# Gated block: spectral convolution, bidirectional RWKV recurrence, mixture of experts

A Trainium2 kernel in Tile, and a series of changes to it. Each change is traced through the code, then its result is given.

The kernel normalises and modulates the tokens into hT, projects them, and runs a convolution through a spectrum in the hy section. It then runs a bidirectional chunked recurrence over six units (two groups, three batches of chunks) in stages pieces, scores, inverses, levels, values and steps, whose operations a Plan records and then issues. Ring buffers from turns and buf carry a unit's operands from stage to stage, and the count passed to buf says how many units can be alive at once. DRAM tiles such as h_d, g_d, u_d and y_d carry results from one section to the next, after which a merge and sixteen routed experts follow. Tile orders everything by tracked accesses, and a pool that opens where an earlier one closed waits for the earlier tiles to be released.

## The inputs

The reference program's inputs, by name, type and shape:

~~~text
x: float32 [1, 512, 1024]
c: float32 [1, 1024]
ctx: float32 [1, 256, 1024]
c_ctx: float32 [1024]
mod_w: float32 [1, 1024, 6144]
mod_b: float32 [1, 6144]
norm1_pre: float32 [1, 1024]
norm1_post: float32 [1, 1024]
norm2_pre: float32 [1, 1024]
norm2_post: float32 [1, 1024]
w_in: float32 [1, 1024, 5376]
hy_conv_w: float32 [1, 3, 1536]
hy_conv_b: float32 [1, 1536]
hy_ffn_w1: float32 [1, 33, 64]
hy_ffn_b1: float32 [1, 64]
hy_ffn_w2: float32 [1, 64, 64]
hy_ffn_b2: float32 [1, 64]
hy_ffn_w3: float32 [1, 64, 1024]
hy_freq: float32 [1, 64]
hy_bias: float32 [1, 512]
hy_proj: float32 [1, 512, 1024]
rw_mu: float32 [1, 2, 1792]
rw_w0: float32 [1, 2, 512]
rw_w_up: float32 [1, 2, 64, 512]
rw_a0: float32 [1, 2, 512]
rw_a_up: float32 [1, 2, 64, 512]
rw_g_up: float32 [1, 128, 512]
rw_k_k: float32 [1, 512]
rw_k_a: float32 [1, 512]
rw_r_k: float32 [1, 8, 64]
rw_ln_g: float32 [1, 512]
rw_ln_b: float32 [1, 512]
rw_proj: float32 [1, 512, 1024]
w_out: float32 [1, 1024, 1024]
router_w: float32 [1, 1024, 16]
exp_w1: float32 [1, 16, 1024, 2048]
exp_w3: float32 [1, 16, 1024, 2048]
exp_w2: float32 [1, 16, 2048, 1024]
~~~

## The kernel

This version passes the check below. Parts that the changes do not touch are left out, as marked.

~~~python
import math
from contextlib import ExitStack
import numpy as np
import concourse.bass as bass
import concourse.tile as tile
from concourse import mybir
F32 = mybir.dt.float32
F32R = mybir.dt.float32r
BF16 = mybir.dt.bfloat16
AF = mybir.ActivationFunctionType
ALU = mybir.AluOpType
AX = mybir.AxisListType
PSUM = bass.MemoryType.PSUM
P = 128
D = 1024
T = 512
CT = 256
S = T + CT
HYW = 512
HY = 1536
RW = 1792
NE = 16
CAP = 64
DF = 2048
KD = D // P
C = 64
NCH = S // C
NCC = CT // C
BASE = 16
NM0 = 4
NST = 1
MLAG = 1
NW0 = 16
NWM = (0, 8, 0, 0, 0, 0, 0, 0)
HB = (0, 1) * 4
PJO = ((1, 0), (0, 1))
HPB = 300
NPW = 256
NRAW = 2
NW3 = 2
NGT = 5
EWS = ((0,), (0,), (0,))
NMW, NW2, NWH = 2, 5, 3
FW = 72 + 64 + 2 * HYW
DECAY = -math.exp(-0.5) / 2.0
EPS = 1e-6
EPS_LN = 64e-5
NMS, NAR, NBK, NUV, NBT = (3, 2), 3, 1, 2, 2
WORDS = {"k3": 3 * T}
TWO = {"w1": 2, "ta": 2, "gs": 2}
ROWS = [("c", 8), ("c_ctx", 8), ("norm1_pre", 8), ("rw_mu", 28), ("rw_w0", 8), ("rw_a0", 8), ("rw_k_k", 4),
        ("rw_k_a", 4), ("rw_r_k", 4), ("rw_ln_g", 4), ("rw_ln_b", 4), ("hy_bias", 4), ("norm2_pre", 8),
        ("hy_conv_w", 36), ("hy_conv_b", 12), ("mod_b", 48)]
ROWSPLIT = 12
def row_places():
    at, place, t = 0, {}, 0
    for n, (name, k) in enumerate(ROWS):
        if n == ROWSPLIT:
            t, at = 1, 0
        place[name] = (t, at, k)
        at += k
    return place
PLACE = row_places()
def tables():
# ... lines 65 to 75 left out
    def off(b, rows, cols):
        return (rows // (2 * b) == cols // (2 * b)) & (rows // b % 2 == 0) & (cols // b % 2 == 1)
# ... lines 78 to 89 left out
    kc["cmask"] = cm
    at, where, parts = 0, {}, []
    for n, a in kc.items():
        where[n] = (at, a.shape[1])
        at += a.shape[1]
        parts.append(a)
    kcon = np.concatenate(parts, 1).astype(f)
# ... lines 97 to 115 left out
WHERE, TABLES = tables()
# ... lines 117 to 139 left out
class Plan:
    def __init__(self, nc):
        self.on, self.ops, self.open, self.nc = False, [], None, nc
        self.last = {}
    def engine(self, name):
        real, plan = getattr(self.nc, name), self
        class Proxy:
            def __getattr__(self, what):
                f = getattr(real, what)
                if not plan.on:
                    return f
                return lambda *a, **k: plan.add(name, what, f, a, k)
        return Proxy()
    def cut(self):
        self.open = None
    @staticmethod
    def region(ap):
        lo, hi = 0, 0
        for s, n in list(ap.ap)[1:]:
            lo, hi = lo + min(0, s * (n - 1)), hi + max(0, s * (n - 1))
        if str(ap.space).endswith(bass.MemoryType.DRAM):
            return ap.tensor.name, 0, 1, 0, 1 << 40, True
        w, n = ap.ap[0]
        p, f = ap.offset // w, ap.offset % w
        return ap.tensor.name, p, p + n, f + lo, f + hi + 1, False
# ... lines 165 to 218 left out
            def after(j, full):
                if j != i:
                    o["pred"][j] = o["pred"].get(j, False) or full
# ... lines 222 to 278 left out
def program(nc, tc, I, out, dbg=None):
    ctx = ExitStack()
    plan = Plan(nc)
    V, G, A, TE, SY = (plan.engine(e) for e in ("vector", "gpsimd", "scalar", "tensor", "sync"))
    cut = plan.cut
    def dump(name, ap):
        if dbg and name in dbg:
            SY.dma_start(out=dbg[name], in_=ap)
    def mm(*a, **k):
        return TE.matmul(*a, **k)
    def act(out, in_, func, bias=0.0, scale=1.0, accum=None):
        kw = {} if accum is None else {"accum_out": accum}
        if func == AF.Copy:
            return A.activation(out, in_, func, scale=scale, **kw)
        return A.activation(out, in_, func, bias=bias, scale=scale, **kw)
    def tt(e, out, a, b, op):
        e.tensor_tensor(out, a, b, op=op)
    def stt(out, a, s, b, op0, op1):
        V.scalar_tensor_tensor(out, a, s, b, op0=op0, op1=op1)
    def ts(e, out, a, s1, s2=None, op0=ALU.mult, op1=None):
        kw = {} if op1 is None else {"op1": op1}
        e.tensor_scalar(out, a, s1, s2, op0=op0, **kw)
    def parts(hi, lo, raw, e=V):
        act(hi, raw, AF.Copy)
        tt(e, lo, raw, hi, ALU.subtract)
    cp = ctx.enter_context(tc.tile_pool(name="const", bufs=1))
    raws = ctx.enter_context(tc.tile_pool(name="raw", bufs=NRAW))
    zl = cp.tile([P, P], BF16, name="zl")
    V.memset(zl, 0.0)
    def raw_tile(name):
        return raws.tile([P, 1024], F32, tag="raw", name=name)
    kcon = cp.tile([P, TABLES["k_con"].shape[1]], F32, name="kcon")
    def K(name, n=None):
        a, w = WHERE[name]
        return kcon[:, a:a + w]
    ident = K("ident")
    def transpose(out, in_, n=P):
        TE.transpose(out, in_, ident[0:n, 0:n])
    cols = cp.tile([P, 2, P], F32, name="cols")
    def col(name, i=0, n=1):
        t, a, k = PLACE[name]
        return cols[:, t, a + i:a + i + n]
    mcol = cp.tile([P, 4, KD, 2], F32, name="mcol")
    modA = cp.tile([P, 2, KD, 2], F32, name="modA")
    par = cp.tile([P, 64], F32, name="par")
    hinv = cp.tile([P, 4], F32, name="hinv")
    m_d = tc.dram_tile([2, D], F32, name="m_d")
    g_d = tc.dram_tile([16, P, T], F32, name="g_d")
    h_d = tc.dram_tile([2, P, KD, T // 2], F32, name="h_d")
    vt_d = tc.dram_tile([4, S, P], F32, name="vt_d")
    u_d = tc.dram_tile([4, P, T], F32, name="u_d")
    y_d = tc.dram_tile([4, P, T], F32, name="y_d")
    rings = {}
    def turns(key, make, n):
        r = rings.setdefault(key, [[], 0])
        if len(r[0]) < n:
            r[0].append(make(f"{key}_{len(r[0])}"))
        r[1] += 1
        return r[0][(r[1] - 1) % n]
    cz_d = tc.dram_tile([12, P, S], F32, name="cz_d")
    k3_d = tc.dram_tile([4, P, 3, S], F32, name="k3_d")
    w_in = I["w_in"]
    with ExitStack() as t1:
        ps = t1.enter_context(tc.tile_pool(name="ps", bufs=1, space=PSUM))
        def bank(tag, bufs, name):
            return ps.tile([P, 512], F32, tag=tag, bufs=bufs, name=name)
        def pmm(name):
            return bank("mm", 1, name)
        def pfl(name):
            return bank("fl", 1, name)
        def pump(n, bk, after):
            zw = zl.rearrange("p (a b) -> p a b", a=1).to_broadcast([P, NPW // P, P])
            with tc.issue_after(after.ins) if after else ExitStack():
                for _ in range(n):
                    mm(bk[:, 256:256 + NPW].rearrange("p (a b) -> p a b", b=P), zl, zw, start=True, stop=True)
        turn = [0]
        def pxx(name):
            turn[0] += 1
            return (pmm, pfl, lambda n: bank("sc", 2, n), lambda n: bank("st", 2, n), lambda n: bank("sc", 2, n),
                    lambda n: bank("st", 2, n))[turn[0] % 6](name)
        tw = t1.enter_context(ExitStack())
        tp = tw.enter_context(tc.tile_pool(name="t1", bufs=1))
        we = t1.enter_context(ExitStack())
        wp = we.enter_context(tc.tile_pool(name="wp", bufs=1, side="right"))
        def columns(o, name, hp):
            w = raw_tile(f"w_{name}").rearrange("p (k f) -> p k f", k=KD)
            SY.dma_start(out=w, in_=w_in[o // P])
            h = wp.tile([P, KD, P], F32R, tag="wh", bufs=NWH, name=f"wh_{name}")
            l = wp.tile([P, KD, P], F32R, tag="wl", bufs=NWH, name=f"wl_{name}")
            parts(h, l, w)
            return h, l
        filler = [raw_tile]
        def project(pt, w, src):
            n = src[0].shape[2]
            for k in range(KD):
                mm(pt[:, :n], w[0][:, k, :], src[0][:, k, :], start=k == 0, stop=False)
            for i, j in PJO:
                for k in range(KD):
                    last = mm(pt[:, :n], w[i][:, k, :], src[j][:, k, :], start=False, stop=(i, j) == PJO[1] and k == KD - 1)
            return last
        def taps(dst, pt, n, before, centre, after, bias=0.0):
            act(dst, pt[:, :n], AF.Identity, bias=bias, scale=centre)
            stt(dst[:, 1:n], pt[:, 0:n - 1], before, dst[:, 1:n], ALU.mult, ALU.add)
            stt(dst[:, 0:n - 1], pt[:, 1:n], after, dst[:, 0:n - 1], ALU.mult, ALU.add)
        def rw_col(pt, dst, w, m, src):
            last = project(pt, w, src)
            taps(dst, pt, src[0].shape[2], col("rw_mu", m), par[:, m:m + 1], col("rw_mu", 14 + m))
            return last
        early_w, stage = [], []
        sc = tp.tile([P, KD, 32], F32, name="sc")
        sg = tp.tile([P, T], F32, name="sg")
        lw = tp.tile([P, S], F32, name="lw")
        def mod_tiles(n):
            ws = []
            for kh in range(2):
                if early_w:
                    pool, tag = early_w[0]
                    size = 2048 if tag in ("hca", "hcb") else 4096
                    if not stage:
                        t_ = pool.tile([P, size], F32, tag=tag, name=f"mw{n}{kh}")
# ... lines 399 to 408 left out
        def mod_both(n, v, ws):
# ... lines 410 to 415 left out
            mp = ep.tile([P, 256], F32, tag="mp", bufs=2, name=f"mp{n}")
# ... lines 417 to 423 left out
        def mod_sum(n):
            ws = mod_tiles(n)
            for k in range(4):
                act(ws[k], ws[k], AF.Copy, scale=sc[:, k, 0:1])
                stt(ws[k], ws[k + 4], sc[:, k + 4, 0:1], ws[k], ALU.mult, ALU.add)
            for k in range(2):
                tt(G, ws[k], ws[k], ws[k + 2], ALU.add)
            acc = pc_.tile([P, 256], F32, tag="acc", bufs=MLAG + 1, name=f"acc{n}")
            tt(G, acc, ws[0], ws[1], ALU.add)
            return acc
        def mod_columns(n, v, acc):
            pc = bank("lv", 1, f"pc{n}")
            for i in range(2):
                mm(pc[:, i:i + 1], acc[:, i * P:(i + 1) * P], K("ones"), start=True, stop=True)
            o = (n % 4) * 2
            tt(V, mcol[:, v, o:o + 2, 0], pc[:, 0:2], col("mod_b", 2 * n, 2), ALU.add)
        def mod_row(n, i, acc):
            b = tp.tile([1, 256], F32, tag="mb", name=f"mb{n}")
            SY.dma_start(out=b, in_=I["mod_b"][0:1, n * 256:(n + 1) * 256])
            pc = bank("lv", 1, f"pc{n}")
            mm(pc[0:1, 0:256], K("ones"), acc, start=True, stop=True)
            tt(V, b, pc[0:1, 0:256], b, ALU.add)
            SY.dma_start(out=m_d[i:i + 1, (n % 4) * 256:(n % 4 + 1) * 256], in_=b)
        p1 = t1.enter_context(ExitStack())
        pc_ = p1.enter_context(tc.tile_pool(name="pc", bufs=1))
        with ExitStack() as e1:
            ep = e1.enter_context(tc.tile_pool(name="early", bufs=1))
            early_w += [(pc_, t_) for t_ in ("ha", "hb", "hca", "hcb", "Hs")]
            kt = ep.tile([P, T + HYW + 4], F32, name="kt")
            fw = ep.tile([64, FW], F32, name="fw")
            A.dma_start(out=cols, in_=I["cols"])
            A.dma_start(out=fw, in_=I["filt"])
            A.dma_start(out=kt[:33, 0:T], in_=I["k_t"][:33, 0:T])
            A.dma_start(out=kt[:, T:], in_=I["k_t"][:, T:])
            xt = ep.tile([P, 6, D], F32, name="xt")
            MORD = (0, 4, 1, 5, 2, 6, 3, 7)
# ... lines 460 to 469 left out
            f1 = pc_.tile([P, 4, HYW], F32, tag="RR", name="f1")
            fs_ = pc_.tile([P, 4, HYW], F32, tag="II", name="fs_")
            th = ep.tile([P, 16], F32, name="th")
            cc = col("c", 0, 16)
            G.memset(sc, 0.0)
            act(th[:, 0:16], cc, AF.Tanh, scale=0.5)
            stt(th[:, 0:16], th[:, 0:16], 1.0, cc, ALU.add, ALU.mult)
            ts(V, sc[:, :, 0], th[:, 0:8], 0.5)
            ts(V, sc[:, :, 1], th[:, 8:16], 0.5)
            for n in range(4):
                act(fs_[:, n, :], kt[:, T:T + HYW], AF.Exp, scale=kt[:, T + HYW + n:T + HYW + n + 1])
            mu0, mu1 = col("rw_mu", 0, 14), col("rw_mu", 14, 14)
            tt(V, par[:, 0:14], mu0, mu1, ALU.add)
# ... lines 483 to 489 left out
            rk = col("rw_r_k", 0, 4)
            tt(V, par[:, 46:50], ka, rk, ALU.mult)
            stt(par[:, 50:54], rk, 2.0, par[:, 46:50], ALU.mult, ALU.subtract)
            ts(V, par[:, 46:50], par[:, 46:50], 0.5)
            V.memset(par[:, 54:55], EPS)
            V.memset(par[:, 55:56], EPS_LN)
            hT = [pc_.tile([P, KD, T], F32R, tag=f"h{t_}", name=f"h{t_}") for t_ in "ab"]
            hTc = [pc_.tile([P, KD, CT], F32R, tag=f"hc{t_}", name=f"hc{t_}") for t_ in "ab"]
            ss = ep.tile([P, 8], F32, name="ss")
            junk = ep.tile([P, D], BF16, name="junk")
            for n in range(6):
                act(junk, xt[:, n, :], AF.Square, accum=ss[:, n:n + 1])
                if n not in (3, 5):
                    continue
                r = slice(0, 4) if n == 3 else slice(4, 6)
                act(ss[:, r], ss[:, r], AF.Sqrt, bias=par[:, 54:55], scale=1.0 / D)
                V.reciprocal(ss[:, r], ss[:, r])
                for m in range(r.start, r.stop):
# ... lines 508 to 514 left out
            for k in range(KD):
                ph = bank("st", 2, f"ph{k}")
                for n in range(4):
                    transpose(ph[:, n * P:(n + 1) * P], xt[:, n, k * P:(k + 1) * P])
                act(hT[0][:, k, :], ph, AF.Identity, bias=mcol[:, 0, k, 0:1], scale=modA[:, 0, k, 0:1])
                hraw = ep.tile([P, T], F32, tag="hraw", bufs=3, name=f"hraw{k}")
                ts(V, hraw, ph, modA[:, 0, k, 0:1], mcol[:, 0, k, 0:1], ALU.mult, ALU.add)
                tt((V, G)[HB[k]], hT[1][:, k, :], hraw, hT[0][:, k, :], ALU.subtract)
                SY.dma_start(out=h_d[:, :, k].rearrange("h p t -> p h t"), in_=hraw.rearrange("p (h t) -> p h t", h=2))
            for k in range(KD):
                pc = bank("st", 2, f"phc{k}")
                for n in range(2):
                    transpose(pc[:, n * P:(n + 1) * P], xt[:, 4 + n, k * P:(k + 1) * P])
                hc = ep.tile([P, CT], F32, tag="hc", bufs=2, name=f"hc{k}")
                ts(V, hc, pc[:, :CT], modA[:, 0, k, 1:2], mcol[:, 0, k, 1:2], ALU.mult, ALU.add)
                parts(hTc[0][:, k, :], hTc[1][:, k, :], hc, G)
            if dbg and "hT" in dbg:
                for k in range(KD):
                    dd = ep.tile([P, T], F32, tag="fv", name=f"dd{k}")
                    tt(V, dd, hT[0][:, k, :], hT[1][:, k, :], ALU.add)
                    SY.dma_start(out=dbg["hT"][:, k, :], in_=dd)
            hid = kt[:33, 0:T]
            wgt = fw[:33, 0:64]
            MAGIC = 1.5 * 2.0 ** 23
# ... lines 539 to 541 left out
            for lay in range(2):
                pf = pmm(f"pf{lay}")
                mm(pf[:64, :], wgt, hid, start=True, stop=True)
                v = ep.tile([64, T], F32, tag="ab", bufs=2, name=f"fv{lay}")
                kk_ = ep.tile([64, T], F32, tag="f0", bufs=2, name=f"fk{lay}")
# ... lines 547 to 552 left out
                hid = ep.tile([64, T], F32, tag="fh", bufs=2, name=f"fh{lay}")
                act(hid, v, AF.Sin)
                wgt = fw[:, 72:136]
            asum = pc_.tile([P, HYW], F32, tag="asum", name="asum")
            for n in range(4):
                f0 = ep.tile([P, HYW], F32, tag="f0", bufs=2, name=f"f0{n}")
                for half, f in ((0, f0), (1, f1[:, n, :])):
                    pf = bank("sc", 2, f"pw{n}{half}")
                    mm(pf, hid[:, n * P:(n + 1) * P], fw[:, 136 + half * HYW:136 + (half + 1) * HYW], start=True, stop=True)
                    tt(V, f, pf, fs_[:, n, :], ALU.mult)
                    if n == 0 and half == 1:
                        V.memset(f1[0:1, 0, :], 0.0)
                    if n == 0 and half == 0:
                        act(asum, f, AF.Abs)
                    else:
                        ab = ep.tile([P, HYW], F32, tag="ab", bufs=2, name=f"ab{n}{half}")
                        act(ab, f, AF.Abs)
                        tt(G, asum, asum, ab, ALU.add)
                tt(V, fs_[:, n, :], f0, f1[:, n, :], ALU.add)
                tt(V, f1[:, n, :], f0, f1[:, n, :], ALU.subtract)
        with ExitStack() as e3:
            hp = e3.enter_context(tc.tile_pool(name="hy", bufs=1))
            u = hp.tile([P, 8, T], F32, name="u")
            filler[0] = lambda name: hp.tile([P, 1024], F32, tag="mw", bufs=NMW, name=name)
            todo, summed = list(range(8, 24)), []
            def mods():
                if todo:
                    n = todo.pop(0)
                    summed.append((n, mod_sum(n)))
            def mods_end(after):
                if len(summed) > MLAG or summed and not todo:
                    n, acc = summed.pop(0)
                    with tc.issue_after(after.ins):
                        if 12 <= n < 20:
                            mod_columns(n, n // 4 - 1, acc)
                        else:
                            mod_row(n, int(n >= 20), acc)
            Hs = pc_.tile([P, 8, HYW], F32, tag="Hs", name="Hs")
            left = [(i, q) for q in range(2) for i in range(2)]
            def spectrum():
                if left:
                    i, q = left.pop(0)
                    kh = hp.tile([P, 4, P], F32, tag="t_", bufs=1, name=f"kh{i}{q}")
# ... lines 596 to 607 left out
            eo = [hp.tile([P, 2, HYW], F32, tag=f"eo{q}", name=f"eo{q}") for q in range(2)]
            for g in range(4):
                for q in (1, 2, 0):
# ... lines 611 to 625 left out
                    zt = u[:, 4 + g, :] if q == 2 else u[:, g, :] if q == 0 else hp.tile([P, T], F32, tag="zt", bufs=2, name=f"zt{n}")
# ... lines 627 to 633 left out
                for q, fold in ((0, ALU.add), (1, ALU.subtract)):
                    f = hp.tile([P, T // 2], F32, tag="fold", bufs=1, name=f"fold{g}{q}")
# ... lines 636 to 648 left out
            def rwkv_column(m):
                w = columns(HY + P * m, f"c{m}", hp)
                mods()
                cz = hp.tile([P, S], F32, tag="cz", bufs=2, name=f"cz{m}")
# ... lines 653 to 656 left out
                if m >= 4:
                    if m >= 8:
                        SY.dma_start(out=cz_d[m], in_=cz)
                        vt = hp.tile([P, 6, P], F32, tag="vt", name=f"vt{m}")
# ... lines 661 to 666 left out
                    else:
                        g = m - 4
                        kk = hp.tile([P, S], F32, tag="kk", name=f"kk{g}")
                        nv = hp.tile([P, S], F32, tag="nv", name=f"nv{g}")
# ... lines 671 to 678 left out
                        SY.dma_start(out=k3_d[g][:, 0], in_=kk)
                        for n, (x0, x1) in ((1, (kk, cz)), (2, (cz, kk))):
                            SY.dma_start(out=k3_d[g][0:64, n], in_=x0[0:64])
                            SY.dma_start(out=k3_d[g][64:128, n], in_=x1[64:128])
                else:
                    SY.dma_start(out=cz_d[m][:, CT:], in_=cz[:, CT:])
            for m in (4, 8, 5, 9, 6, 10, 7, 11, 0):
                rwkv_column(m)
            kf = pc_.tile([P, 2, 2 * T], F32, tag="hca", name="kf")
            SY.dma_start(out=kf, in_=I["k_f"].rearrange("(n p) f -> p n f", p=P))
            ki = pc_.tile([P, 4, T], F32, tag="hcb", name="ki")
            SY.dma_start(out=ki, in_=I["k_i"].rearrange("(n p) f -> p n f", p=P))
            if dbg and "H" in dbg:
                SY.dma_start(out=dbg["H"].rearrange("q p f -> p q f"), in_=Hs)
            RR = pc_.tile([P, 4, HYW], F32, tag="RR", name="RR")
            II = pc_.tile([P, 4, HYW], F32, tag="II", name="II")
            for f in range(4):
                if f < 3:
                    rwkv_column(1 + f)
                pe, po = pxx(f"pE{f}"), pxx(f"pO{f}")
                for pt, q in ((pe, 0), (po, 1)):
                    for n in range(2):
                        mm(pt, kf[:, n, q * T + f * P:q * T + (f + 1) * P], eo[q][:, n, :], start=n == 0, stop=n == 1)
                t_ = hp.tile([P, 2, HYW], F32, tag="t_", name=f"t_{f}")
                tt(V, RR[:, f, :], pe, Hs[:, f, :], ALU.mult)
                tt(V, t_[:, 0, :], po, Hs[:, 4 + f, :], ALU.mult)
                tt(V if f == 3 else G, RR[:, f, :], RR[:, f, :], t_[:, 0, :], ALU.add)
                tt(V, II[:, f, :], po, Hs[:, f, :], ALU.mult)
                tt(V, t_[:, 1, :], pe, Hs[:, 4 + f, :], ALU.mult)
                tt(V if f == 3 else G, II[:, f, :], II[:, f, :], t_[:, 1, :], ALU.subtract)
            for g in range(4):
                pt = pxx(f"pye{g}")
                for f in range(4):
                    mm(pt[:, 0:256], RR[:, f, g * P:(g + 1) * P], ki[:, f, 0:256], start=f == 0, stop=f == 3)
                po = pxx(f"pyo{g}")
                for f in range(4):
                    mm(po[:, 0:256], II[:, f, g * P:(g + 1) * P], ki[:, f, 256:512], start=f == 0, stop=f == 3)
                yo = hp.tile([P, 256], F32, tag="fold", bufs=1, name=f"yo{g}")
                act(yo, po[:, 0:256], AF.Copy)
                yy = hp.tile([P, T], F32, tag="zt", bufs=2, name=f"yy{g}")
                tt(V, yy[:, 256:512], pt[:, 0:256], yo, ALU.add)
                tt(V, yy[:, 255::-1], pt[:, 0:256], yo, ALU.subtract)
                z = u[:, 4 + g, :]
                act(z, z, AF.Copy, scale=col("hy_bias", g))
                stt(yy, yy, hinv[:, g:g + 1], z, ALU.mult, ALU.add)
                tt(V, yy, yy, u[:, g, :], ALU.mult)
                SY.dma_start(out=u_d[g], in_=yy)
                if dbg and "yhy" in dbg:
                    SY.dma_start(out=dbg["yhy"][:, g, :], in_=yy)
        p1.close()
        we.close()
        with ExitStack() as e2:
            rp = e2.enter_context(tc.tile_pool(name="rw", bufs=1, reuse_waits="tile"))
            fwd_seq = list(range(NCH))
            bwd_seq = list(range(NCC - 1, -1, -1)) + list(range(NCH - 1, NCC - 1, -1))
            seqs = (fwd_seq, bwd_seq)
            HR = (slice(0, 64), slice(64, 128))
            def buf(key, shape, n=1):
                size = math.prod(shape[1:])
                t = turns(key, lambda name: rp.tile([P, WORDS.get(key, size)], F32, name=name), TWO.get(key, n))[:, 0:size]
                if len(shape) == 2:
                    return t
                d = "abcdef"[:len(shape) - 1]
                return t.rearrange(f"p ({' '.join(d)}) -> p {' '.join(d)}", **dict(zip(d[1:], shape[2:])))
            free = {"sc": ["sc", "sc", "mm"], "st": ["st", "st"], "lv": ["lv"], "ya": ["ya"], "fl": ["fl"]}
            sbank = lambda key, n, name: turns("ps" + key, lambda name: bank(free[key][0], free[key].count(free[key][0]), name)
                                               if len(rings["ps" + key][0]) < 2 else bank("mm", 1, name), len(free[key]))
            smm = lambda name: sbank("sc", 2, name)
            sfl = lambda name: sbank("fl", 1, name)
            N_d = [tc.dram_tile([32, C + 1, C], F32, name=f"N_d{n}") for n in range(2)]
            X_d = [tc.dram_tile([64, 2, 33, 32], F32, name=f"X_d{n}") for n in range(2)]
            zx = buf("k3", [P, 3 * T])
            G.memset(zx, 0.0)
            for x_d in X_d:
                f = x_d.shape[0] * 2 * 33 * 32 // P
                SY.dma_start(out=x_d.rearrange("m a s t -> (m a s t)").rearrange("(p f) -> p f", p=P), in_=zx[:, 0:f])
            xfs = [rp.tile([P, 2, 2, 4, C], F32, name=f"xf{i}") for i in range(2)]
            for xf in xfs:
                G.memset(xf, 0.0)
            def blocks(dram, first, n, width=C):
                return bass.AP(dram.tensor, dram.offset + first * (width + 1) * width,
                               [[BASE * (width + 1), n * width // BASE], [width, BASE], [1, BASE]])
            us = [rp.tile([P, 2, P], F32, name=f"us{g}") for g in range(4)]
            for g in range(4):
                SY.dma_start(out=us[g], in_=I["ups"][g])
            def gates(i, half, h):
                pt = sfl(f"pgate{half}{i}")
                for n in range(2):
                    o = HY + RW + ((i + n) % 2) * D + ((i + n) // 2) * P
                    w = turns("raw", raw_tile, NRAW).rearrange("p (k f) -> p k f", k=KD)
                    SY.dma_start(out=w, in_=w_in[o // P])
                    for k in range(KD):
                        mm(pt[:, 256 * n:256 * n + 256], w[:, k, :], h[:, k, :], start=k == 0, stop=k == KD - 1)
                        if k % 2:
                            cut()
                t_ = buf("stg", [P, T], NST)
                act(t_, pt, AF.Tanh, scale=0.5)
                SY.dma_start(out=g_d[i:i + 2, :, half * 256:half * 256 + 256].rearrange("n p t -> p n t"),
                             in_=t_.rearrange("p (n t) -> p n t", n=2))
            bs = [rp.tile([P, T], F32, name=f"bs{g}") for g in range(4)]
            Y = [rp.tile([P, 2, T], F32, name=f"Y{i}") for i in range(2)]
            for key, shape in (("hh", [P, KD, T // 2]), ("stg", [P, T]), ("gm2", [P, P]), ("v8", [P, 8])):
                buf(key, shape)
            state = [None, None]
            plan.on = True
            def both(ap, bt):
                if bt == 0:
                    return ap.rearrange("p (a c t) -> p a c t", a=1, t=C).to_broadcast([P, 2, 4, C])
                ap = ap.rearrange("p (a c t) -> p a c t", a=2, t=C)
                return ap if bt == 1 else ap[:, ::-1]
            def pieces(u):
                sg, bt, nm = u["sg"], u["bt"], u["nm"]
                AA = u["AA"] = buf("AA", [P, 2, 2, 4, C], NAR)
                AR = u["AR"] = buf("AR", [P, 2, 2, 4, C], NAR) if bt else None
                BK = u["BK"] = buf("BK", [P, 2, 2, 4, 2, C], NBK)
                F = u["F"] = buf("F", [P, 4, 2, 2], 3)
                FE = u["FE"] = buf("FE", [P, 2, 2], 3)
                n = T if bt else CT
                b4 = lambda t: t.rearrange("p a (c t) -> p a c t", t=C)
                for gi in range(2):
# ... lines 799 to 811 left out
                    for i, dst in enumerate((w1, ta)):
                        for d in range(2):
                            b0 = 14 + 8 * i + 4 * d + g
                            act(dst[:, d], pus[i][:, CT * d:CT * (d + 1)], AF.Tanh, bias=par[:, b0:b0 + 1], scale=0.5)
                    flat = lambda t: t.rearrange("p a t -> p (a t)")
                    ts(V, flat(w1), flat(w1), 1.0, None, ALU.add)
# ... lines 818 to 869 left out
            def scores(u, part):
                nm, AR, BK = u["nm"], u["AR" if part else "AA"], u["BK"]
                M = [buf(f"M{h}{part}", [P, 2, 2, 4, C], NMS[part]) for h in range(2)]
# ... lines 873 to 892 left out
            def inverses(u):
# ... lines 894 to 901 left out
                F_, B_ = slice(0, n), slice(n, 2 * n)
# ... lines 903 to 907 left out
                def contract(out_, sizes, x, y):
                    p_ = pr[0:2 * n, 0:math.prod(sizes)].rearrange("p (a b c) -> p a b c", b=sizes[1], c=sizes[2])
                    tt(V, p_, x, y, ALU.mult)
                    V.tensor_reduce(out=out_, in_=p_, axis=AX.X, op=ALU.add)
# ... lines 912 to 923 left out
            def levels(u):
                nm, M, x_d = u["nm"], u["MA"], u["X_d"]
                XX = buf("XX", [P, 2, 4, 4, 32])
                PP = buf("PP", [P, 2, 2, 4, 32])
                P2 = buf("P2", [P, 2, 4, 32])
                XF = u["X"] = u["xf"]
                R = [[slice(64 * h + 32 * a, 64 * h + 32 * a + 32) for a in range(2)] for h in range(2)]
                FC = (slice(0, 32), slice(32, 64))
# ... lines 932 to 939 left out
                def each(fn):
                    for gi in range(2):
                        for j in range(4):
                            for h in range(2):
                                for a in range(2):
                                    fn(R[h][a], h, a, gi, j)
                def m32(out_, lhs, rhs, r, c):
                    mm(out_, lhs, rhs, start=True, stop=True, tile_position=(r.start, c.start))
# ... lines 948 to 990 left out
            def values(u):
                nm, sg, bt, BK = u["nm"], u["sg"], u["bt"], u["BK"]
                UV = u["UV"] = [buf(f"UV{h}", [P, 2, 2, 4, C], NUV) for h in range(2)]
                BT = u["BT"] = buf("BT", [P, 2, 2, 4, P], NBT)
# ... lines 995 to 1010 left out
            def steps(u):
                nm, sg, bt = u["nm"], u["sg"], u["bt"]
                M, X, UV, BT, AA, AR, F = (u[n] for n in ("MA", "X", "UV", "BT", "AA", "AR", "F"))
# ... lines 1014 to 1074 left out
            def epilogue(g):
                y = Y[g // 2][:, g % 2]
                if dbg and "ysum" in dbg:
                    SY.dma_start(out=dbg["ysum"][:, g, :], in_=y)
                pep = lambda n: sbank("sc", 2, f"{n}{g}")
                gup = buf("gm2", [P, P])
                SY.dma_start(out=gup, in_=I["rw_g_up"][0][:, g * P:(g + 1) * P])
                pm_ = pep("pmu")
                mm(pm_, K("bones"), y, start=True, stop=True)
                stt(y, pm_, -1.0 / C, y, ALU.mult, ALU.add)
                cut()
                sq = buf("rz", [P, T])
                act(sq, y, AF.Square)
                pm_ = pep("pva")
                for i in range(4):
                    mm(pm_[:, 2 * i:2 * i + 2], sq[:, i * P:(i + 1) * P], K("bones")[:, 0:65:64], start=True, stop=True)
                cut()
                v8 = buf("v8", [P, 8])
                act(v8, pm_[:, 0:8], AF.Sqrt, bias=par[:, 55:56], scale=1.0 / C)
                V.reciprocal(v8, v8)
                vw = buf("E3", [P, 8, C])
                A.copy(out=vw, in_=v8.rearrange("p (h a) -> p h a", a=1).to_broadcast([P, 8, C]))
                vw = vw.rearrange("p h c -> p (h c)")
                pm_ = pep("pvb")
                for i in range(4):
                    mm(pm_[:, i * P:(i + 1) * P], vw[:, i * P:(i + 1) * P], ident, start=True, stop=True)
                cut()
                tt(V, y, pm_, y, ALU.mult)
                ts(V, y, y, col("rw_ln_g", g), col("rw_ln_b", g), ALU.mult, ALU.add)
                tt(G, y, y, bs[g], ALU.add)
                pg = pep("pg")
                mm(pg, gup, sg, start=True, stop=True)
                cut()
                stt(y, pg, 0.5, y, ALU.mult, ALU.mult)
                SY.dma_start(out=y_d[g], in_=y)
                if dbg and "yrw" in dbg:
                    SY.dma_start(out=dbg["yrw"][:, g, :], in_=y)
            units = [dict(sg=n % 2, bt=n // 2, nm=f"{n % 2}{n // 2}", N_d=N_d[n % 2], X_d=X_d[n % 2], xf=xfs[n % 2]) for n in range(6)]
# ... lines 1113 to 1118 left out
                stage(scores, n + 2, 0)
                stage(inverses, n + 2)
                stage(levels, n + 1)
                stage(steps, n)
            for g in range(4):
                epilogue(g)
            for half in range(2):
                hh = buf("hh", [P, KD, T // 2])
                SY.dma_start(out=hh, in_=h_d[half])
                for i in range(0, 16, 2):
                    gates(i, half, hh)
            plan.run(tc)
            ts(V, modA[:, 1, :, 0], mcol[:, 3, :, 0], 1.0, None, ALU.add)
            tt(V, modA[:, 1, :, 0], modA[:, 1, :, 0], col("norm2_pre", 0, 8), ALU.mult)
            dump("mcol", mcol)
        tw.close()
    w2p = ctx.enter_context(tc.tile_pool(name="w2p", bufs=NW2, side="right", reuse_waits="tile"))
    slots, chunks = [w2p], [0]
    def wchunk(name):
        pool = slots[chunks[0] % len(slots)]
        chunks[0] += 1
        return pool.tile([P, 4096], F32, tag="w2", name=name)
    t2 = ctx.enter_context(ExitStack())
    ps = t2.enter_context(tc.tile_pool(name="ps2", bufs=1, space=PSUM))
    def bank(tag, bufs, name):
        return ps.tile([P, 512], F32, tag=tag, bufs=bufs, name=name)
    xp = t2.enter_context(tc.tile_pool(name="xp", bufs=1, side="right", reuse_waits="tile"))
    xs = xp.tile([P, 4096], F32, tag="w2", name="xs").rearrange("p (n d) -> p n d", n=4)
    mp = t2.enter_context(tc.tile_pool(name="moe", bufs=1, reuse_waits="tile"))
    xn = mp.tile([P, 4, D], F32, name="xn")
    sm = mp.tile([P, 4, 8], F32, name="sm")
    rt = mp.tile([P, KD, NE], F32, name="rt")
    x1_d = tc.dram_tile([4, P, D], F32, name="x1_d")
    def halves(w, k, name, hl):
        src = w.rearrange("(k p) f -> p k f", p=P)
        f = src.shape[2]
        n = max(1, 1024 // f)
        hl = [x.bitcast(F32R).rearrange("p (k f) -> p k f", k=k) for x in hl]
        for i in range(0, k, n):
            raw = raws2().rearrange("p (k f) -> p k f", k=n)
            SY.dma_start(out=raw, in_=src[:, i:i + n])
            parts(hl[0][:, i:i + n], hl[1][:, i:i + n], raw)
        return hl
    def mm3(pt, lhs, rhs, steps, first=True, last=True):
        for i, (a, b) in enumerate(steps):
            mm(pt, lhs[0][a], rhs[0][b], start=first and i == 0, stop=False)
            mm(pt, lhs[0][a], rhs[1][b], start=False, stop=False)
            cut()
        for i, (a, b) in enumerate(steps):
            mm(pt, lhs[1][a], rhs[0][b], start=False, stop=last and i == len(steps) - 1)
            if i % 2:
                cut()
    with ExitStack() as e4:
        op = e4.enter_context(tc.tile_pool(name="op", bufs=1, reuse_waits="tile"))
        rings.clear()
        mixT = [op.tile([P, KD, T], F32R, name=f"mix{t_}") for t_ in "hl"]
        m2row = op.tile([P, D], F32, name="m2row")
        yh = [[op.tile([P, 4, T], F32R, name=f"y{t_}{q}") for t_ in "hl"] for q in range(2)]
        rtm = op.tile([P, 2, KD, NE], F32, name="rtm")
        rts = op.tile([P, NE], F32, name="rts")
        all1 = op.tile([P, P], F32, name="all1")
        lg = mp.tile([P, 4, NE], F32, name="lg")
# ... lines 1181 to 1185 left out
        def raws2():
            passes[0] += 1
            some = [xs[:, n, :] for n in range(4)] + rows2 if passes[0] < 13 else rows2
            return some[passes[0] % len(some)]
        half = lambda: turns("gt", lambda name: op.tile([P, T], F32, name=name), NGT)
# ... lines 1191 to 1225 left out
        def project_out(n, ks, first, last):
            for q in range(2):
                if first:
                    outs[n, q] = pxx()
                mm3(outs[n, q], mixT, wo[q], [((slice(None), k, slice(n * P, (n + 1) * P)), (slice(None), k)) for k in ks], first, last)
# ... lines 1231 to 1267 left out
    mp = t2.enter_context(tc.tile_pool(name="moe2", bufs=1, reuse_waits="tile"))
    mo = mp.tile([P, 4, D], F32, name="mo")
    posm = mp.tile([NE, T], F32, name="posm")
    affT = mp.tile([NE, T], F32, name="affT")
    w3p = t2.enter_context(tc.tile_pool(name="w3p", bufs=NW3, reuse_waits="tile"))
    slots[:] = [w2p] * NW2 + [w3p] * NW3 + [xp]
    chunks[0] = 0
    sx = mp.tile([P, 4, 3], F32, name="sx")
# ... lines 1276 to 1287 left out
    m8 = mp.tile([NE, 8], F32, name="m8")
# ... lines 1289 to 1294 left out
    one = mp.tile([NE, T], F32, tag="ye", bufs=2, name="one")
# ... lines 1296 to 1304 left out
    posT = mp.tile([P, 4, NE], F32, name="posT")
    V.tensor_copy(posT, pt[:, 0:4 * NE].rearrange("p (n e) -> p n e", n=4))
    for q in range(NE // 2):
        OH = mp.tile([P, 4, 2, CAP], F32, tag="OH", bufs=2, name=f"OH{q}")
# ... lines 1309 to 1322 left out
        sel = mp.tile([NE, 2, CAP], F32, tag="sel", bufs=2, name=f"sel{q}")
# ... lines 1324 to 1327 left out
        gb = mp.tile([P, T], F32, tag="gb", name=f"gb{q}")
# ... lines 1329 to 1331 left out
        oT = mp.tile([P, T], F32, tag="oT", bufs=2, name=f"oT{q}")
        stt(oT, pb, K("iota"), gb, ALU.is_equal, ALU.mult)
        ye = mp.tile([P, D], F32, tag="ye", bufs=2, name=f"ye{q}")
        for e1 in range(2):
            e = 2 * q + e1
            py = bank("py", 1, f"py{e}")
            for b in range(4):
# ... lines 1339 to 1351 left out
                hd = mp.tile([P, 256], F32, tag="hd", bufs=2, name=f"hd{e}{b}")
# ... lines 1353 to 1357 left out
                hT_ = mp.tile([P, 256], F32, tag="hT_", bufs=2, name=f"hT{e}{b}")
# ... lines 1359 to 1399 left out
_PLAIN = ['x', 'ctx', 'mod_b', 'norm1_post', 'norm2_post', 'hy_proj', 'rw_g_up', 'rw_proj', 'w_out', 'router_w']
def kernel(**inputs):
# ... lines 1402 to 1407 left out
    for name, a in arrays.items():
        I[name[3:]] = nc.dram_tensor(name, a.shape, mybir.dt.from_np(a.dtype), kind="ExternalInput").ap()
    out = nc.dram_tensor("out_0", (1, T, D), F32, kind="ExternalOutput").ap()
# ... lines 1411 to 1415 left out
~~~

## The check

Each version is built for the chip and then run in the instruction-level simulator with its race detector on. The run must end, and the outputs must be finite and agree with the reference within bounds. A version can fail by a data race (a PSUM bank conflict among them), a semaphore race, a deadlock, NaN or inf, wrong values, a read of memory that it has not written, or a refusal by the build. The simulator fills memory that was never written with NaN and refuses most reads of bytes that still belong to an earlier tile. Tile gives a tile its slot at its first write; tiles of one tag take their slots in the order in which the code first writes them, while other ready work may be reordered; a deadlock over slots is found when the kernel is built.

## Change 1, to the kernel above

~~~diff
--- before.py
+++ after.py
@@ -37,6 +37,7 @@
 HPB = 300
 NPW = 256
 NRAW = 2
+NGE = 4
 NW3 = 2
 NGT = 5
 EWS = ((0,), (0,), (0,))
@@ -338,6 +339,8 @@
     cz_d = tc.dram_tile([12, P, S], F32, name="cz_d")
     k3_d = tc.dram_tile([4, P, 3, S], F32, name="k3_d")
     w_in = I["w_in"]
+    gate_at = lambda i: HY + RW + i % 2 * D + i // 2 * P
+    gate_w = lambda i: w_in[gate_at(i) // P]
     with ExitStack() as t1:
         ps = t1.enter_context(tc.tile_pool(name="ps", bufs=1, space=PSUM))
         def bank(tag, bufs, name):
@@ -761,12 +764,19 @@
             us = [rp.tile([P, 2, P], F32, name=f"us{g}") for g in range(4)]
             for g in range(4):
                 SY.dma_start(out=us[g], in_=I["ups"][g])
+            early = [buf("hh", [P, KD, T // 2])]
+            SY.dma_start(out=early[0], in_=h_d[0])
+            for n in range(NRAW):
+                early.append(turns("raw", raw_tile, NRAW).rearrange("p (k f) -> p k f", k=KD))
+                SY.dma_start(out=early[-1], in_=gate_w(NGE + n))
             def gates(i, half, h):
                 pt = sfl(f"pgate{half}{i}")
                 for n in range(2):
-                    o = HY + RW + ((i + n) % 2) * D + ((i + n) // 2) * P
-                    w = turns("raw", raw_tile, NRAW).rearrange("p (k f) -> p k f", k=KD)
-                    SY.dma_start(out=w, in_=w_in[o // P])
+                    if early:
+                        w = early.pop(0)
+                    else:
+                        w = turns("raw", raw_tile, NRAW).rearrange("p (k f) -> p k f", k=KD)
+                        SY.dma_start(out=w, in_=gate_w(i + n))
                     for k in range(KD):
                         mm(pt[:, 256 * n:256 * n + 256], w[:, k, :], h[:, k, :], start=k == 0, stop=k == KD - 1)
                         if k % 2:
@@ -777,7 +787,7 @@
                              in_=t_.rearrange("p (n t) -> p n t", n=2))
             bs = [rp.tile([P, T], F32, name=f"bs{g}") for g in range(4)]
             Y = [rp.tile([P, 2, T], F32, name=f"Y{i}") for i in range(2)]
-            for key, shape in (("hh", [P, KD, T // 2]), ("stg", [P, T]), ("gm2", [P, P]), ("v8", [P, 8])):
+            for key, shape in (("stg", [P, T]), ("gm2", [P, P]), ("v8", [P, 8])):
                 buf(key, shape)
             state = [None, None]
             plan.on = True
@@ -1123,9 +1133,12 @@
             for g in range(4):
                 epilogue(g)
             for half in range(2):
-                hh = buf("hh", [P, KD, T // 2])
-                SY.dma_start(out=hh, in_=h_d[half])
-                for i in range(0, 16, 2):
+                if half:
+                    hh = buf("hh", [P, KD, T // 2])
+                    SY.dma_start(out=hh, in_=h_d[half])
+                else:
+                    hh = early.pop(0)
+                for i in range(NGE, 16, 2):
                     gates(i, half, hh)
             plan.run(tc)
             ts(V, modA[:, 1, :, 0], mcol[:, 3, :, 0], 1.0, None, ALU.add)
~~~

The change loads hh and the first NRAW gate weight tiles ahead of the planned section through the list early, and starts the gates loop at NGE. Two things are to be checked: whether early hands out hh and the weight tiles in the order in which gates uses them, and whether all sixteen rows of g_d are written before they are read.

`early` is built as `hh`, then `gate_w(4)`, then `gate_w(5)`. For `half` 0 the loop does `hh = early.pop(0)`, and `gates(4, 0, hh)` pops the two weight tiles for n = 0 and n = 1. Those are the tiles that `gate_w(i + n)` names. The list is then empty, so `gates(6, 0, hh)` goes back to the ring, and `half` 1 reloads `hh` from `h_d[1]`. The order is right.

`g_d` is `[16, P, T]`. The store in `gates` covers `g_d[i:i + 2]`, and i now runs over `range(NGE, 16, 2)`: 4, 6, 8, 10, 12, 14. Six calls in each half fill rows 4 to 15. No other printed line stores into `g_d`, and the diff adds none.

Rows 0 to 3 are real gates. By `gate_at`, rows 0 and 2 are the first 256 columns of one D-wide gate block and rows 1 and 3 those of the other. The merge, whose loads of `g_d` are among the lines left out, needs all 1024 columns of both. Loading such a row reads 128 × 512 floats that nothing wrote, and the simulator supplies NaN.

Verdict: it produces NaN or inf.

Result: the version produced NaN or inf.

~~~text
NonfiniteError: g_d_72 has 65536 nan elements, 100%
~~~

## Change 2, to the kernel above

~~~diff
--- before.py
+++ after.py
@@ -37,6 +37,7 @@
 HPB = 300
 NPW = 256
 NRAW = 2
+NGE = 4
 NW3 = 2
 NGT = 5
 EWS = ((0,), (0,), (0,))
@@ -338,6 +339,8 @@
     cz_d = tc.dram_tile([12, P, S], F32, name="cz_d")
     k3_d = tc.dram_tile([4, P, 3, S], F32, name="k3_d")
     w_in = I["w_in"]
+    gate_at = lambda i: HY + RW + i % 2 * D + i // 2 * P
+    gate_w = lambda i: w_in[gate_at(i) // P]
     with ExitStack() as t1:
         ps = t1.enter_context(tc.tile_pool(name="ps", bufs=1, space=PSUM))
         def bank(tag, bufs, name):
@@ -723,6 +726,13 @@
                 stt(yy, yy, hinv[:, g:g + 1], z, ALU.mult, ALU.add)
                 tt(V, yy, yy, u[:, g, :], ALU.mult)
                 SY.dma_start(out=u_d[g], in_=yy)
+                if g < NGE:
+                    w = columns(gate_at(g), f"g{g}", hp)
+                    pt = pxx(f"pg{g}")
+                    project(pt, w, hT)
+                    t_ = hp.tile([P, S], F32, tag="cz", bufs=2, name=f"tg{g}")[:, 0:T]
+                    act(t_, pt, AF.Tanh, scale=0.5)
+                    SY.dma_start(out=g_d[g], in_=t_)
                 if dbg and "yhy" in dbg:
                     SY.dma_start(out=dbg["yhy"][:, g, :], in_=yy)
         p1.close()
@@ -761,12 +771,19 @@
             us = [rp.tile([P, 2, P], F32, name=f"us{g}") for g in range(4)]
             for g in range(4):
                 SY.dma_start(out=us[g], in_=I["ups"][g])
+            early = [buf("hh", [P, KD, T // 2])]
+            SY.dma_start(out=early[0], in_=h_d[0])
+            for n in range(NRAW):
+                early.append(turns("raw", raw_tile, NRAW).rearrange("p (k f) -> p k f", k=KD))
+                SY.dma_start(out=early[-1], in_=gate_w(NGE + n))
             def gates(i, half, h):
                 pt = sfl(f"pgate{half}{i}")
                 for n in range(2):
-                    o = HY + RW + ((i + n) % 2) * D + ((i + n) // 2) * P
-                    w = turns("raw", raw_tile, NRAW).rearrange("p (k f) -> p k f", k=KD)
-                    SY.dma_start(out=w, in_=w_in[o // P])
+                    if early:
+                        w = early.pop(0)
+                    else:
+                        w = turns("raw", raw_tile, NRAW).rearrange("p (k f) -> p k f", k=KD)
+                        SY.dma_start(out=w, in_=gate_w(i + n))
                     for k in range(KD):
                         mm(pt[:, 256 * n:256 * n + 256], w[:, k, :], h[:, k, :], start=k == 0, stop=k == KD - 1)
                         if k % 2:
@@ -777,7 +794,7 @@
                              in_=t_.rearrange("p (n t) -> p n t", n=2))
             bs = [rp.tile([P, T], F32, name=f"bs{g}") for g in range(4)]
             Y = [rp.tile([P, 2, T], F32, name=f"Y{i}") for i in range(2)]
-            for key, shape in (("hh", [P, KD, T // 2]), ("stg", [P, T]), ("gm2", [P, P]), ("v8", [P, 8])):
+            for key, shape in (("stg", [P, T]), ("gm2", [P, P]), ("v8", [P, 8])):
                 buf(key, shape)
             state = [None, None]
             plan.on = True
@@ -1123,9 +1140,12 @@
             for g in range(4):
                 epilogue(g)
             for half in range(2):
-                hh = buf("hh", [P, KD, T // 2])
-                SY.dma_start(out=hh, in_=h_d[half])
-                for i in range(0, 16, 2):
+                if half:
+                    hh = buf("hh", [P, KD, T // 2])
+                    SY.dma_start(out=hh, in_=h_d[half])
+                else:
+                    hh = early.pop(0)
+                for i in range(NGE, 16, 2):
                     gates(i, half, hh)
             plan.run(tc)
             ts(V, modA[:, 1, :, 0], mcol[:, 3, :, 0], 1.0, None, ALU.add)
~~~

The change computes the first NGE gate rows with project inside the hy section, preloads hh and two weight tiles through early, and starts the gates loop at NGE. Two things are to be checked: whether hT and the slots of tags cz, wh and raw are available to the added projections, and whether early's pops pair hh and each weight tile with the g_d rows that gates writes.

`hT` lives in `pc_`, and `p1.close()` stands after the loop that holds the added lines. The hy section reuses `hca` and `hcb` for `kf` and `ki`, but these are the slots of `hTc`, while `project(pt, w, hT)` needs `ha` and `hb`. `columns` takes one `raw` tile, freed by `parts`, and a `wh`/`wl` pair with `NWH` = 3, freed by its own matmuls. The `cz` tile has the usual `[P, S]` shape and two slots, whose earlier tiles are read by instructions already issued in code order. `pt` has 512 columns, one bank, and is released by the `act`. Nothing here waits on later work.

`early` holds `hh`, `gate_w(4)`, `gate_w(5)`. `half` 0 pops `hh`, and `gates(4, 0, hh)` pops the two weights, which match `i + n` = 4 and 5. The next printed `turns("raw", ...)` call, in `gates(6, 0, hh)`, returns the first raw tile after its matmuls were recorded.

The added store fills rows 0 to 3, one whole row per g. Six `gates` calls per half fill rows 4 to 15 in both column halves. All sixteen rows are written, and `h_d` is still stored before both loads.

Verdict: it passes the check.

Result: the version passed the check.

## Change 3, on top of change 2

~~~diff
--- before.py
+++ after.py
@@ -771,27 +771,21 @@
             us = [rp.tile([P, 2, P], F32, name=f"us{g}") for g in range(4)]
             for g in range(4):
                 SY.dma_start(out=us[g], in_=I["ups"][g])
-            early = [buf("hh", [P, KD, T // 2])]
-            SY.dma_start(out=early[0], in_=h_d[0])
-            for n in range(NRAW):
-                early.append(turns("raw", raw_tile, NRAW).rearrange("p (k f) -> p k f", k=KD))
-                SY.dma_start(out=early[-1], in_=gate_w(NGE + n))
-            def gates(i, half, h):
-                pt = sfl(f"pgate{half}{i}")
-                for n in range(2):
-                    if early:
-                        w = early.pop(0)
-                    else:
-                        w = turns("raw", raw_tile, NRAW).rearrange("p (k f) -> p k f", k=KD)
-                        SY.dma_start(out=w, in_=gate_w(i + n))
-                    for k in range(KD):
-                        mm(pt[:, 256 * n:256 * n + 256], w[:, k, :], h[:, k, :], start=k == 0, stop=k == KD - 1)
-                        if k % 2:
-                            cut()
+            gw = [[rp.tile([P, 4, P], F32R, name=f"gw{t_}{q}") for t_ in "hl"] for q in range(2)]
+            def gates(i):
+                pt = sfl(f"pgate{i}")
+                w = turns("raw", raw_tile, NRAW).rearrange("p (k f) -> p k f", k=KD)
+                SY.dma_start(out=w, in_=w_in[(HY + RW + i % 2 * D + i // 2 * P) // P])
+                for q in range(2):
+                    parts(gw[q][0], gw[q][1], w[:, 4 * q:4 * q + 4], G)
+                    for a, b in ((0, 0), (0, 1), (1, 0)):
+                        for k in range(4):
+                            mm(pt, gw[q][a][:, k, :], hT[b][:, 4 * q + k, :], start=q + a + b + k == 0, stop=q == a == 1 and k == 3)
+                            if k % 2:
+                                cut()
                 t_ = buf("stg", [P, T], NST)
                 act(t_, pt, AF.Tanh, scale=0.5)
-                SY.dma_start(out=g_d[i:i + 2, :, half * 256:half * 256 + 256].rearrange("n p t -> p n t"),
-                             in_=t_.rearrange("p (n t) -> p n t", n=2))
+                SY.dma_start(out=g_d[i], in_=t_)
             bs = [rp.tile([P, T], F32, name=f"bs{g}") for g in range(4)]
             Y = [rp.tile([P, 2, T], F32, name=f"Y{i}") for i in range(2)]
             for key, shape in (("stg", [P, T]), ("gm2", [P, P]), ("v8", [P, 8])):
@@ -1139,14 +1133,8 @@
                 stage(steps, n)
             for g in range(4):
                 epilogue(g)
-            for half in range(2):
-                if half:
-                    hh = buf("hh", [P, KD, T // 2])
-                    SY.dma_start(out=hh, in_=h_d[half])
-                else:
-                    hh = early.pop(0)
-                for i in range(NGE, 16, 2):
-                    gates(i, half, hh)
+            for i in range(16):
+                gates(i)
             plan.run(tc)
             ts(V, modA[:, 1, :, 0], mcol[:, 3, :, 0], 1.0, None, ALU.add)
             tt(V, modA[:, 1, :, 0], modA[:, 1, :, 0], col("norm2_pre", 0, 8), ALU.mult)
~~~

The change replaces the half-width gates and its early preloads with a version that splits weights into gw, multiplies them by hT at full width, and runs for all sixteen rows. Two things are to be checked: whether the start and stop flags in gates make one accumulation group over pt, and whether hT's storage in pc_ still belongs to hT when gates reads it.

The flag `start=q + a + b + k == 0` is true once, at the first of 2 × 3 × 4 = 24 matmuls, and `stop` is true once, at q = 1, a = 1, k = 3, the last. The Trainium skill's page "PSUM — Partial Sum Buffer" says the first matmul of a group clears the bits and the rest accumulate, so `pt` is one group.

`hT` is two 16 KB tiles per partition in `pc_`, which `p1.close()` ends before the pool `rw` opens in the same place, above the still open `t1` pool. Laid out in code order, `rw` holds `zx` (6 KB), `xfs` (8 KB) and `us` (4 KB), then `gw` at 18 to 26 KB. Whether `ha`, `hb` or the 16 KB of `RR`, `II` come first in `pc_`, bytes 16 to 32 KB belong to `hT`.

The first write of `gw`, in `parts`, waits for the release of `hT`. That release waits for every reader of the tile of `hT` on those bytes, including matmuls of all sixteen `gates` calls. The first of these reads `gw[0][0]`, which `parts` has not written. None of the sixteen calls can issue a matmul, and the circle is closed.

Verdict: it deadlocks.

Result: the version deadlocked.

~~~text
DeadlockException: Deadlock detected!
  line 1419, in kernel: with tile.TileContext(nc) as tc:
~~~
